# A change to a kernel

A Trainium2 kernel in raw Bass. Each change is traced through the code before it is run; then its result is given, and at the end why.

## The inputs

From the reference program:

~~~python
D_MODEL = 1024
BATCH = 1
SEQ = 256
DEPTH = 2
N_MIXERS = 2
N_POOL_LAYERS = (DEPTH + 1) // 2
N_ATTN_LAYERS = DEPTH // 2
ALPHA = (2.0 * DEPTH) ** 0.25
BETA = (8.0 * DEPTH) ** -0.25
LN_EPS = 1e-5
POOL_WINDOWS = (2, 4, 8, 16)
N_GROUPS = len(POOL_WINDOWS)
GROUP_W = D_MODEL // N_GROUPS
HEAD_DIM = 64
N_HEADS = D_MODEL // (2 * HEAD_DIM)
V_DIM = 2 * HEAD_DIM
D_ATTN = N_HEADS * V_DIM
Q_BLOCK = 128
NUM_BUCKETS = 32
MAX_EXACT = NUM_BUCKETS // 2
MAX_DISTANCE = 128
D_FF = ((int(math.ceil(8 * D_MODEL / 3)) + 255) // 256) * 256
DEPTH_2 = 1
N_HEADS_A = 8
N_HEADS_B = 8
D_A = N_HEADS_A * HEAD_DIM
D_B = N_HEADS_B * HEAD_DIM
N_IDX_HEADS = 8
IDX_DIM = 64
D_RNN = 512
N_RNN_BLOCKS = 8
RNN_BLOCK = D_RNN // N_RNN_BLOCKS
CONV_WIDTH = 4
LRU_C = 8.0
D_FF_2 = 4 * D_MODEL
MOBA_BLOCK = 256
MOBA_TOPK = 3
DSA_MAX_TOPK = 256
N_BUCKETS = 32
N_BRANCHES = 3
N_ATTN_HEADS = N_HEADS_A + N_HEADS_B
EPS = 1e-6
NEG = -1e30
D_IN = sum(IN_SPLITS)
_drawn_inputs = setup_inputs
def setup_inputs(seed=0):
    out = dict(first_inputs(seed))
    for name, value in second_inputs(seed + 1).items():
        if name != "x":
            out[name + "_2"] = value
    return out
def setup_inputs(seed=0):
    import zlib
    import numpy as np
    out = dict(_drawn_inputs(seed))
    spreads = {}
    factors = {'pool_scale': 4.373, 'subln_g': 5.042, 'b_r_2': 8.0, 'b_i_2': 6.576}
    for name, (base, spread) in spreads.items():
        noise = np.random.default_rng([zlib.crc32(name.encode()), seed]).standard_normal(out[name].shape)
        drawn = base * np.exp(spread * noise) if base else spread * noise
        out[name] = __import__('jax').numpy.asarray(drawn.astype(out[name].dtype))
    for name, factor in factors.items():
        out[name] = (out[name] * factor).astype(out[name].dtype)
    return out
~~~

## The kernel

This version passes the check below. Parts that the changes do not touch are left out, as marked.

~~~python
import math
from contextlib import ExitStack
import numpy as np
import concourse.bass as bass
from concourse import mybir
F32 = mybir.dt.float32
F32R = mybir.dt.float32r
ALU = mybir.AluOpType
ACT = mybir.ActivationFunctionType
P = 128
SEQ = 256
NT = SEQ // P
D = 1024
KT = D // P
# ... lines 15 to 19 left out
EPS = 1e-6
# ... lines 21 to 23 left out
HEADS = 8
# ... lines 25 to 30 left out
CT = D_RNN // P
# ... lines 32 to 65 left out
U_MLP = U_WO2 + 4
U_END = U_MLP + 2 * NCH2
# ... lines 68 to 71 left out
def lo_place(unit):
# ... lines 73 to 76 left out
    if U_MLP < unit < U_END - 1 and (unit - U_MLP) % 2:
# ... lines 78 to 81 left out
    if U_HEAD <= unit < U_HEAD + 8:
        return unit - U_HEAD
    if U_MOBA <= unit < U_MOBA + 4:
        return A_MOBA + unit - U_MOBA
    if U_DSA <= unit < U_DSA + 4:
        return A_DSA + unit - U_DSA
    return None
def mixer_turns():
    turns = []
    started, scored, applied = A_MOBA, A_MOBA, A_MOBA
    for unit in range(U_VA, U_GATE):
        apply = applied if applied < scored else None
        score = scored if scored < started else None
        applied += apply is not None
        scored += score is not None
        started += step_of(unit) is not None
        turns.append((unit, apply, score))
    assert applied == scored == started == A_END
    return turns
TURNS = mixer_turns()
# ... lines 102 to 107 stand in the diff
for _u in (*range(U_HEAD, U_HEAD + 8), *range(U_QI, U_KI + 1), *range(U_MOBA, U_GATE)):
    COPIED[_u] = len(COPIED)
CHUNKS = [(0, 0), (0, 1), (1, 0), (1, 1), (0, 2), (1, 2)]
ROWS = {}
_row = 0
for _name, _n in (("conv_b_2", 4), ("b_r_2", 4), ("b_i_2", 4), ("lru_lambda_2", 4), ("conv_w_2", 16),
                  ("subln_g", 1)):
    ROWS[_name] = (_row, _n)
    _row += _n
NROWS = _row
def buckets():
    rel = np.arange(384) - 127
    n = np.maximum(rel, 0)
    nf = np.maximum(n, 1).astype(np.float32)
    large = 16 + (np.log(nf / np.float32(16)) / np.float32(math.log(MAXD / 16)) * np.float32(16)).astype(np.int32)
    b = np.where(n < 16, n, np.minimum(large, NBUCK - 1))
    one = ((b[None] == np.arange(NBUCK)[:, None]) & (rel >= 0)[None]).astype(np.float32)
    mask = np.where(rel >= 0, 0.0, NEG).astype(np.float32)
    return np.concatenate([one, mask[None]])
def pool_matrices():
# ... lines 128 to 141 left out
def build(nc, t, out):
    with ExitStack() as ctx:
        def sb(name, shape, dt=F32):
            return ctx.enter_context(nc.sbuf_tensor(name, shape, dt))
        def sem(name):
            return ctx.enter_context(nc.semaphore(name))
# ... lines 148 to 151 left out
        x = sb("x_rows", [P, NT, D])
# ... lines 153 to 157 left out
        gb = sb("gb", [P, 3, D])
# ... lines 159 to 168 left out
        wi_s = sb("wi_s", [P, NT, IDX_HEADS])
        stats = sb("stats", [P, NT, 2, 6])
        mv = sb("mv", [P, NT, 2])
        vareps = sb("vareps", [P, 16])
        rstd = sb("rstd", [P, 16])
# ... lines 174 to 177 left out
        sumsq = sb("sumsq", [P, 2, HEADS])
# ... lines 179 to 200 left out
        nbuf = view(10240, NT, D)
        v1, o1 = view(0, NT, D), view(2048, NT, D)
# ... lines 203 to 205 left out
        v_a, v_b = view(0, NT, 512), view(1024, NT, 512)
# ... lines 207 to 213 left out
        head_scr, sq_scr = view(10240, NT, P), view(8192, NT, D)
        merged, sig, prod = view(0, KT, SEQ), view(2048, 4, SEQ), view(3072, 4, SEQ)
        banks8 = ctx.enter_context(nc.psum_tensor("bank", [P, 8, 512], F32))
        bank = [banks8[:, i, :] for i in range(8)]
# ... lines 218 to 235 left out
        x_in = [sem(f"x_in{i}") for i in range(NT)]
# ... lines 237 to 254 left out
        rows_done = sem("rows_done")
        v_link = sem("v_link")
        s_link = sem("s_link")
        var_ready = sem("var_ready")
        rstd_ready = sem("rstd_ready")
        ss_ready = sem("ss_ready")
# ... lines 261 to 286 left out
        applied = sem("applied")
        o_copied = sem("o_copied")
        o_squared = sem("o_squared")
        wi_turned = sem("wi_turned")
        dotted = sem("dotted")
        dots_relu = sem("dots_relu")
        dots_used = sem("dots_used")
        conv_ready = sem("conv_ready")
        ri_ready = sem("ri_ready")
        ri_act = sem("ri_act")
        ri_sig = sem("ri_sig")
        lru_act = sem("lru_act")
        lru_u2 = sem("lru_u2")
        lru_root = sem("lru_root")
        gelu_sq = sem("gelu_sq")
        gelu_z = sem("gelu_z")
        gelu_t = sem("gelu_t")
        yc_ready = sem("yc_ready")
        yc_rounded = sem("yc_rounded")
        y_ready = sem("y_ready")
        gate_act = sem("gate_act")
# ... lines 308 to 314 stand in the diff
            return slice(h * 512, (h + 1) * 512)
        def col(name, k=0):
            at = ROWS[name][0] + k
            return par[:, at:at + 1]
        SMALL = 16 * 4
        def cols(name, k):
            at = ROWS[name][0] + k
            return par[:, at:at + 4]
        def part(tile, slot, a):
            return tile[slot][:, :].rearrange("p (a b) -> p a b", a=a)
        def by_rows(w, k0, nk, c0, nc_):
            return w[k0 * P:(k0 + nk) * P, c0:c0 + nc_].rearrange("(k p) c -> p k c", p=P)
        def load(eng, unit, slot, parts, waits=True):
            if waits:
                eng.wait_ge(lo_done, unit - (SLOTS - 1))
            for dst, src in parts:
                eng.dma_start(dst, src).then_inc(raw_in[slot], 16)
        def halved(slot, src):
            a, b = src.shape[1:]
            dst = raw[slot][:, 0:a * b].rearrange("p (a b) -> p a b", a=a)
            return [(dst[:, h * a // 2:(h + 1) * a // 2, :], src[:, h * a // 2:(h + 1) * a // 2, :]) for h in (0, 1)]
# ... lines 336 to 341 left out
        def load_ffn(eng, f):
# ... lines 343 to 347 left out
            if u0 == 0:
                load_unit(eng, 2, by_rows(gate, 0, KT, CH, CH))
                load_unit(eng, 3, by_rows(up, 0, KT, CH, CH))
                load_unit(eng, 4, by_rows(down, 0, 2, 0, D))
# ... lines 352 to 360 left out
            load_unit(eng, u0 + 3 * NCH - 1, by_rows(down, DFF // P - 2, 2, 0, D))
        def load_mlp(eng):
# ... lines 363 to 374 left out
            load_unit(eng, U_END - 1, by_rows(down, DFF2 // P - 2, 2, 0, D))
        @block.sync
        def _(eng):
            eng.dma_start(pool_m, t["c_pool"]).then_inc(pool_m_in, 16)
            for i in range(NT):
# ... lines 380 to 383 left out
            def load_ln0():
                for r, name in enumerate(("ln_mix_g", "ln_mix_b")):
                    src = t[name].rearrange("a b -> (a b)")[0:D]
                    eng.dma_start(gb[:, r, :], src.partition_broadcast(P)).then_inc(ln0_in, 16)
# ... lines 388 to 390 left out
            for j in range(4):
                load_unit(eng, U_V + j, by_rows(w, 2 * j, 2, 2 * D, D))
            for h in range(HEADS):
                load_heads(eng, U_HEAD + h, w, h * VD, D + h * VD)
            for j in range(4):
                load_unit(eng, U_WO + j, by_rows(t["w_o"], 2 * j, 2, 0, D))
# ... lines 397 to 400 left out
            for j in range(2):
                load_unit(eng, U_QI + j, by_rows(w, 0, KT, O_QI + 256 * j, 256))
            load_unit(eng, U_KI, by_rows(w, 0, KT, O_KI, 72))
            for j in range(2):
                load_unit(eng, U_VB + j, by_rows(w, 4 * j, 4, O_VB, 512))
            for j in range(4):
                load_heads(eng, U_MOBA + j, w, O_QA + P * j, O_KA + P * j)
            for j in range(2):
                load_unit(eng, U_XC + j, by_rows(w, 0, KT, O_XC + 256 * j, 256))
            for j in range(4):
                load_heads(eng, U_DSA + j, w, O_QB + P * j, O_KB + P * j)
            for j in range(2):
                load_unit(eng, U_YC + j, by_rows(w, 0, KT, O_YC + 256 * j, 256))
            for c in range(6):
                of_half, b = CHUNKS[c]
                for j in range(2):
                    load_unit(eng, U_GATE + 3 * c + j, by_rows(w, 0, KT, O_GT + b * D + of_half * 512 + j * 256, 256))
                load_unit(eng, U_GATE + 3 * c + 2,
                          by_rows(t[("w_pa_2", "w_pb_2", "w_pc_2")[b]], 0, 4, of_half * 512, 512))
            for j in range(4):
                load_unit(eng, U_WO2 + j, by_rows(t["w_o_2"], 2 * j, 2, 0, D))
# ... lines 422 to 428 stand in the diff
        def mm(*a, **k):
            return nc.tensor.matmul(*a, skip_group_check=True, **k)
        def three(out_, w, w_rest, a, a_rest, start, stop):
            mm(out_, w, a, start=start, stop=False)
            mm(out_, w, a_rest, start=False, stop=False)
            return mm(out_, w_rest, a, start=False, stop=stop)
        def lo_part(slot, place, a):
            return lo_cells[slot][:, place:place + UW].rearrange("p (a b) -> p a b", a=a)
        def project(slot, outs, hi, lo, nk=KT, place=0):
            whi, wlo = part(w_hi, slot, nk), lo_part(slot, place, nk)
            for j, o in enumerate(outs):
                for k in range(nk):
                    c = slice(j * P, (j + 1) * P)
                    last = three(o, whi[:, k, c], wlo[:, k, c], hi[:, k, :], lo[:, k, :], k == 0, k == nk - 1)
            return last
        def apart(banks, w, cols, ks, first):
            for j, b in enumerate(banks):
                for k in ks:
                    last = mm(b[:, 0:cols], w[:, k, j * P:(j + 1) * P], x_both[:, k, 0:cols],
                              start=(first and k == 0), stop=(not first and k == KT - 1))
            return last
        def project_apart(slot, banks, place, narrow_first=False, between=None):
# ... lines 451 to 453 left out
            for n, (w, cols) in enumerate(turns):
                if n and between:
                    between()
                last = apart(banks, w, cols, range(KT), n == 0)
            return last
        def row_phase(eng, unit, rounds, begin):
            for j in range(begin, 2):
# ... lines 461 to 463 left out
                rows((unit + j) % SLOTS, acc, x_hi, x_lo, 2 * j, 2, D, False, False).then_inc(unit_done, 1)
# ... lines 465 to 467 left out
        def rows(slot, banks, hi, lo, k0, nk, width, first, final, tiles=range(NT), between=None, at=None):
            whi, wlo = (part(w, slot, nk) for w in (w_hi, w_lo))
            for i in tiles:
                for k in range(nk):
                    a, al = (v[:, k0 + k, i * P:(i + 1) * P] for v in (hi, lo))
                    start, stop = first and k == 0, final and k == nk - 1
                    cols = [slice(n * 512, (n + 1) * 512) for n in range(width // 512)]
# ... lines 475 to 478 left out
                    if between and k == (nk - 1 if at is None else at):
                        between()
# ... lines 481 to 489 left out
        def last_pair(eng, unit, first, second, ready=None, between=None):
            whi, wlo = (part(w, (unit + 1) % SLOTS, 2) for w in (w_hi, w_lo))
            hi, lo, k0 = second
            for i in range(NT):
                last = rows(unit % SLOTS, acc, *first, 2, D, False, False, (i,), None if i else between, 0)
# ... lines 495 to 500 left out
                for n in range(2):
                    c, tok = half(n), slice(i * P, (i + 1) * P)
                    for k in range(2):
                        last = three(acc[i][n], hi[:, k0 + k, tok], lo[:, k0 + k, tok], whi[:, k, c], wlo[:, k, c],
                                     False, k == 1)
                    if (i, n) != (NT - 1, 1):
                        last.then_inc(rows_done, 1)
            last.then_inc(unit_done, 1)
        def quarter_done(eng, phase, units, i, h):
            if (i, h) == (NT - 1, 1):
                eng.wait_ge(unit_done, units)
            else:
                eng.wait_ge(rows_done, 3 * phase + 2 * i + h + 1)
        acc = [[bank[0][:, :], bank[1][:, :]], [bank[2][:, :], bank[3][:, :]]]
# ... lines 515 to 530 left out
        def pe_pair(eng, p):
# ... lines 532 to 534 left out
            for h in range(2):
                for i in range(NT):
# ... lines 537 to 587 left out
        def pe_turn_hidden(eng, ready, count, b):
            eng.wait_ge(ready, count)
            for i in range(NT):
# ... lines 591 to 594 left out
        def pe_ffn(eng, f, ev, rounds, idle):
# ... lines 596 to 619 left out
            def down(i, unit, slot):
                eng.wait_ge(lo_done, unit + 1)
                eng.wait_ge(h_ready, i + (f * NCH + 1))
                rows(slot, acc, h_hi[0], h_lo[0], 0, 2, D, False, False).then_inc(unit_done, 1)
# ... lines 624 to 637 left out
        def pe_mlp(eng):
# ... lines 639 to 649 left out
            def down(i, unit, slot):
                eng.wait_ge(lo_done, unit + 1)
                eng.wait_ge(m_ready, i + 1)
                rows(slot, acc, h_hi[0], h_lo[0], 0, 2, D, False, False).then_inc(unit_done, 1)
            hi, lo = (part(w, U_MLP % SLOTS, KT) for w in (w_hi, w_lo))
            pe_norm(eng, 5, nbuf, ((0, 0), (0, 1)))
# ... lines 656 to 662 left out
            pe_norm(eng, 5, nbuf, ((1, 0), (1, 1)))
# ... lines 664 to 684 left out
            eng.wait_ge(lo_done, U_END - 1)
            eng.wait_ge(m_ready, NCH2 - 1)
            last_pair(eng, U_END - 2, (h_hi[0], h_lo[0], 0), (h_hi[1], h_lo[1], 0),
# ... lines 688 to 694 left out
        def pe_turn_probs(eng, a):
# ... lines 696 to 700 left out
            for m in range(1 if a < A_MOBA else 2):
                for b in range(3):
                    c = slice(b * P, (b + 1) * P)
                    last = nc.tensor.transpose(bank[6 + m][:, c], prob[:, m, c], ident[:, :])
            last.then_inc(turned, 1)
        def pe_score(eng, a, unit):
# ... lines 707 to 713 left out
            for m in range(2):
                s, r = bank[2 * (a % 2) + m], slice(m * DH, (m + 1) * DH)
# ... lines 716 to 718 left out
        def pe_apply(eng, a):
# ... lines 720 to 725 left out
            if a < A_MOBA:
                h = slice(a * VD, (a + 1) * VD)
# ... lines 728 to 730 left out
            else:
                v = v_a if a < A_DSA else v_b
                for m in range(2):
                    hd = 2 * ((a - A_MOBA) % 4) + m
                    o, h = bank[5][m * DH:(m + 1) * DH, :], slice(hd * DH, (hd + 1) * DH)
# ... lines 736 to 738 left out
        def pe_dots(eng, g):
            if g >= 1:
                eng.wait_ge(dots_relu, 2 * g)
            for m in range(2):
                r, s = slice(m * DH, (m + 1) * DH), bank[2 + m]
# ... lines 744 to 746 left out
        def pe_first_values(eng):
# ... lines 748 to 758 left out
            pe_norm(eng, MIX_NORM, nbuf, ((0, 0), (0, 1)))
# ... lines 760 to 766 left out
            pe_norm(eng, MIX_NORM, nbuf, ((1, 0), (1, 1)))
# ... lines 768 to 776 left out
        def pe_mixer(eng):
            score_unit = {step_of(u): u for u in range(U_QI, U_GATE)}
            for unit, apply, score_step in TURNS[2:]:
# ... lines 780 to 792 left out
                elif U_VB <= unit < U_MOBA:
# ... lines 794 to 796 left out
                    for i in range(NT):
# ... lines 798 to 801 left out
                        if (i, j) == (0, 0):
                            eng.wait_ge(proj_copied, COPIED[U_KI] + 1)
                            for n in range(NT):
# ... lines 805 to 814 left out
        def pe_gates(eng):
# ... lines 816 to 818 left out
            for c in range(CT):
                for e in range(2):
                    r = slice(e * DH, (e + 1) * DH)
# ... lines 822 to 846 left out
        def _(eng):
# ... lines 848 to 855 left out
            for h in range(2):
                mm(bank[h][:, :], warm, scale_rows[:, half(h)], start=True, stop=True)\
                    .then_inc(scale_spread, 1)
            eng.wait_ge(pool_m_in, 16)
            for i, (src, dst) in enumerate(((slice(0, P + REACH), 0), (slice(P + REACH, 2 * P + REACH), P))):
# ... lines 861 to 876 left out
            for i in range(NT):
                for g in range(NG):
# ... lines 879 to 884 left out
                    for k in range(2):
                        last = mm(acc[i][g // 2][:, (g % 2) * 256:(g % 2) * 256 + 256],
# ... lines 887 to 896 left out
            for i in range(NT):
                eng.wait_ge(x_rounded, 4 * V_NORM + 2 * i + 1)
                tile_parts(acc[i], whi, far_hi, 0, range(2), i, True)
                tile_parts(acc[i], wlo, far_hi, 0, range(2), i)
# ... lines 901 to 903 left out
                last = tile_parts(acc[i], whi, far_lo, 0, range(2), i)
            last.then_inc(unit_done, 1)
            for j in range(1, 4):
# ... lines 907 to 909 left out
                rows((U_V + j) % SLOTS, acc, far_hi, far_lo, 2 * j, 2, D, False, j == 3).then_inc(unit_done, 1)
            def open_tile(i):
                eng.wait_ge(logits_read, HEADS - 1 + i)
                for h in range(2):
                    last = mm(acc[i][h], o_hi[:, 0, 0:P], arena_h[:, 0:512], start=True, stop=True)
# ... lines 915 to 933 left out
            def wo_rows(j, i, between=None):
                return rows((U_WO + j) % SLOTS, acc, o_hi, o_lo, 2 * j, 2, D, False, False, (i,), between, 0)
# ... lines 936 to 962 left out
        def round_unit(eng, unit, slot, landed, fresh=False, indexer=False):
# ... lines 964 to 966 left out
            if indexer:
                for o, i in split_views(slot, indexer)[0]:
                    last = nc.scalar.activation(o, i, ACT.Copy)
                last.then_inc(hi_done, 2)
                return
            for h in range(2):
                c = slice(h * UW // 2, (h + 1) * UW // 2)
                nc.scalar.activation(w_hi[slot][:, c], raw[slot][:, c], ACT.Copy).then_inc(hi_done, 1)
        def rest_unit(eng, unit, slot, indexer=False, place=0):
# ... lines 976 to 980 left out
            for h in range(0 if indexer else 2):
                eng.wait_ge(hi_done, unit * 2 + (h + 1))
                c = slice(h * UW // 2, (h + 1) * UW // 2)
# ... lines 984 to 986 left out
        def s_split(eng, unit):
            if unit < U_END:
                round_unit(eng, unit, unit % SLOTS, 32 * (unit // SLOTS + 1), unit < SLOTS, unit == U_KI)
        def v_split(eng, unit):
            if unit < U_END:
                rest_unit(eng, unit, unit % SLOTS, unit == U_KI, lo_place(unit))
        def s_pair(eng, p):
            eng.wait_ge(n_turned, 4 * O_NORM + p + 1)
            nc.scalar.activation(o_hi[:, 2 * p:2 * p + 2, :], bank[7][:, :].rearrange("p (h t) -> p h t", h=2),
                                 ACT.Identity, scale=sub_gain[:, 0:1]).then_inc(x_rounded, 1)
        def s_seed_tile(eng, i, factor):
            for h in range(2):
                nc.scalar.activation(acc[i][h], x[:, i, half(h)], ACT.Copy, scale=factor).then_inc(seeded, 1)
        def s_round(eng, ev, i, h):
            count, b = quarter(ev, i, h)
            eng.wait_ge(n_turned, count)
            nc.scalar.activation(normed(ev)[0][:, 4 * h:4 * h + 4, i * P:(i + 1) * P],
                                 b[:, :].rearrange("p (k t) -> p k t", k=4), ACT.Copy).then_inc(x_rounded, 1)
        def s_rounds(eng, ev, tiles=range(NT)):
# ... lines 1006 to 1008 left out
        def s_seed(eng, n, factor):
            for i in range(NT):
                for h in range(2):
# ... lines 1012 to 1014 left out
                    nc.scalar.activation(acc[i][h], x[:, i, half(h)], ACT.Copy, scale=factor).then_inc(seeded, 1)
        def s_first_round(eng, n, b, rounded):
            eng.wait_ge(h_turned, n)
            nc.scalar.activation(h_hi[0], b[:, :].rearrange("p (a b) -> p a b", a=2), ACT.Copy).then_inc(rounded, 1)
        hidden_rows = ffn_h.rearrange("p (a b) -> p a b", a=2)
        def s_ffn(eng, f):
            u0 = U_FFN[f]
            def tanh_of(i):
                eng.wait_ge(gate_read, i + (f * NCH + 1))
                nc.scalar.activation(ffn_e.rearrange("p (a b) -> p a b", a=2), gate_sum, ACT.Tanh,
                                     scale=0.5).then_inc(tanh_done, 1)
            def first_tanh():
                eng.wait_ge(unit_done, u0 + 1)
                nc.scalar.activation(ffn_e, bank[0][:, :], ACT.Tanh, scale=0.5).then_inc(tanh_done, 1)
            def round_h(i, before, buf=0):
# ... lines 1030 to 1032 left out
                nc.scalar.activation(h_hi[buf], hidden_rows, ACT.Copy).then_inc(h_rounded, 1)
# ... lines 1034 to 1052 left out
        def s_mlp(eng):
            def round_h(i, before, buf=0):
# ... lines 1055 to 1057 left out
                nc.scalar.activation(h_hi[buf], hidden_rows, ACT.Copy).then_inc(m_rounded, 1)
# ... lines 1059 to 1080 left out
        def s_softmax(eng, a):
# ... lines 1082 to 1084 left out
            for m in range(2):
                for i, c in enumerate((slice(0, P), slice(P, 384))):
                    last = nc.scalar.activation(prob_e[:, m, c], logit[:, m, c], ACT.Exp, scale=-1.0,
                                                bias=nmax[:, m, i:i + 1], accum_out=zsum[:, m, i:i + 1])
            last.then_inc(exp_ready, 1)
        def s_out_step(eng, a):
            if a < A_MOBA:
# ... lines 1092 to 1094 left out
                for i in range(NT):
                    last = nc.scalar.activation(head_scr[:, i, :], o1[:, i, a * VD:(a + 1) * VD], ACT.Square,
                                                accum_out=sumsq[:, i, a:a + 1])
            else:
                eng.wait_ge(applied, a + 1)
                b, pr = (a - A_MOBA) // 4, (a - A_MOBA) % 4
                last = nc.scalar.activation(y_hi[:, b, pr, :], bank[5][:, 0:SEQ], ACT.Copy)
            last.then_inc(o_squared, 1)
        def s_copy_unit(eng, unit):
            eng.wait_ge(unit_done, unit + 1)
            both = bank[5 if unit in BANK5 else 4][:, :].rearrange("p (a b) -> p a b", a=2)
            if unit == U_KI:
                nc.scalar.activation(wi_t, bank[4][DH:KI_COLS, 0:SEQ], ACT.Copy)
                nc.scalar.activation(ki[0:DH, :], bank[4][0:DH, 0:SEQ], ACT.Copy)
                nc.scalar.activation(ki[DH:P, :], bank[4][0:DH, 0:SEQ], ACT.Copy).then_inc(proj_copied, 1)
# ... lines 1110 to 1118 left out
            nc.scalar.activation(dst, both, ACT.Copy).then_inc(proj_copied, 1)
        def s_dots(eng, g):
            if g == 0:
                eng.wait_ge(wi_turned, 1)
                nc.scalar.activation(wi_s[:, :, :],
                                     bank[5][:, 0:NT * IDX_HEADS].rearrange("p (a b) -> p a b", a=NT), ACT.Copy)
# ... lines 1125 to 1129 left out
        def s_mixer(eng):
            for unit, apply, score_step in TURNS:
                if apply is not None:
# ... lines 1133 to 1135 left out
                    for m in range(2):
                        last = nc.scalar.activation(prob_t[:, m, :], bank[6 + m][:, 0:384], ACT.Copy)
# ... lines 1138 to 1145 left out
                if unit in (U_VA + 1, U_VB + 1):
                    eng.wait_ge(unit_done, unit + 1)
                    v = v_a if unit < U_VB else v_b
                    for i in range(NT):
                        last = nc.scalar.activation(v[:, i, :], bank[i][:, :], ACT.Copy)
# ... lines 1151 to 1155 left out
        def s_merged(eng, h):
            eng.wait_ge(merged_ready, h + 1)
            nc.scalar.activation(x_hi[:, 4 * h:4 * h + 4, :], merged[:, 4 * h:4 * h + 4, :],
                                 ACT.Identity, scale=0.5).then_inc(merged_rounded, 1)
        def s_gates(eng):
            for c in range(6):
                for j in range(3):
                    s_split(eng, U_GATE + 3 * c + j + 2)
                    if (c, j) == (0, 0):
                        eng.wait_ge(ri_ready, 1)
                        for m, o, f, k in ((0, gr, ACT.Exp, -1.0), (1, gi, ACT.Tanh, 0.5)):
                            for n in range(CT):
                                for e in range(2):
                                    r, q = (slice(at * DH, (at + 1) * DH) for at in (e, m ^ e))
                                    src = bank[2 * e + n // 2][q, (n % 2) * 256:(n % 2) * 256 + 256]
                                    last = nc.scalar.activation(o[r, n, :], src, f, scale=k,
# ... lines 1172 to 1174 left out
                        for i in range(NT):
                            for h in range(2):
                                nc.scalar.activation(acc[i][h], x[:, i, half(h)], ACT.Copy).then_inc(seeded, 1)
                        eng.wait_ge(proj_copied, len(COPIED))
                        nc.scalar.activation(gl, yc, ACT.Square).then_inc(gelu_sq, 1)
                    if (c, j) == (1, 2):
                        eng.wait_ge(ri_sig, CT)
                        for n in range(CT):
                            nc.scalar.activation(rt[:, n, :], gr[:, n, :], ACT.Tanh, scale=lru_c[:, n:n + 1])
                            nc.scalar.activation(ra[:, n, :], gr[:, n, :], ACT.Exp, scale=lru_c[:, n:n + 1])
                            last = nc.scalar.activation(rq[:, n, :], gr[:, n, :], ACT.Exp,
                                                        scale=lru_c[:, CT + n:CT + n + 1])
                        last.then_inc(lru_act, 1)
                        eng.wait_ge(gelu_z, 1)
                        nc.scalar.activation(gl, gl, ACT.Tanh, scale=GELU_B).then_inc(gelu_t, 1)
                    if (c, j) == (2, 2):
                        eng.wait_ge(lru_u2, 1)
                        nc.scalar.activation(rt, rt, ACT.Sqrt, scale=-0.25).then_inc(lru_root, 1)
                    if (c, j) == (4, 0):
                        eng.wait_ge(yc_ready, 1)
                        nc.scalar.activation(y_hi[:, 2], yc, ACT.Copy).then_inc(yc_rounded, 1)
# ... lines 1196 to 1198 left out
                    if j < 2:
# ... lines 1200 to 1202 left out
                        nc.scalar.activation(sig[:, 2 * j:2 * j + 2, :],
                                             bank[4 + j][:, :].rearrange("p (a b) -> p a b", a=2),
                                             ACT.Tanh, scale=0.5).then_inc(gate_act, 1)
            s_merged(eng, 1)
        def s_rms(eng, n, tiles=range(NT)):
            for i in tiles:
                for h in range(2):
                    if n == 0:
                        eng.wait_ge(z_ready, 2 * i + h + 1)
                        src = x[:, i, half(h)]
                    else:
                        quarter_done(eng, 2 + n, U_MLP if n == 1 else U_END, i, h)
                        src = acc[i][h]
                    nc.scalar.activation(sq_scr[:, i, half(h)], src, ACT.Square,
                                         accum_out=sumsq[:, i, h:h + 1]).then_inc(ss_ready, 1)
        @block.scalar
        def _(eng):
# ... lines 1220 to 1227 left out
            nc.scalar.activation(nmax[:, 0, 0:1], minus_half[:, :], ACT.Copy)
            eng.wait_ge(x_in[0], 16)
            for h in range(2):
                eng.wait_ge(scale_copied, h + 1)
                nc.scalar.activation(acc[0][h], x[:, 0, half(h)], ACT.Copy, scale=ALPHA).then_inc(seeded, 1)
            for g in range(NG):
                eng.wait_ge(pooled, g + 1)
                nc.scalar.activation(pool_d[:, 2 * g:2 * g + 2, :], bank[4 + g][:, :].rearrange("p (a b) -> p a b", a=2),
                                     ACT.Copy).then_inc(pool_copied, 1)
# ... lines 1237 to 1240 left out
            nc.scalar.activation(par[:, :], bank[4][:, 0:NROWS], ACT.Copy).then_inc(small_read, 1)
            nc.scalar.activation(vec, bank[4][0:24, 64:448], ACT.Copy, scale=1.0 / SM).then_inc(small_read, 1)
# ... lines 1243 to 1254 left out
            nc.scalar.activation(sp[:, 2, :], sp[:, 1, :], ACT.Exp, scale=-1.0).then_inc(s_link, 1)
# ... lines 1256 to 1261 left out
            for i in range(NT):
                for h in range(2):
                    last = nc.scalar.activation(v1[:, i, h * 512:(h + 1) * 512], acc[i][h], ACT.Copy)
# ... lines 1265 to 1291 left out
            def scaled(i):
                eng.wait_ge(rstd_ready, 12 + 2 * i)
                for h in range(2):
                    eng.wait_ge(zg_ready, 2 * i + h + 1)
                    nc.scalar.activation(nbuf[:, i, half(h)], nbuf[:, i, half(h)], ACT.Identity,
                                         scale=rstd[:, i:i + 1]).then_inc(n_ready, 1)
            s_rms(eng, 0, (0,))
            scaled(0)
            s_rounds(eng, 4, (0,))
            s_split(eng, U_VA + 1)
            s_rms(eng, 0, (1,))
            scaled(1)
            s_rounds(eng, 4, (1,))
            s_mixer(eng)
            s_gates(eng)
            for j in range(3):
                s_split(eng, U_WO2 + j + 2)
            s_rms(eng, 1, (0,))
            s_split(eng, U_MLP + 1)
            s_rms(eng, 1, (1,))
            eng.wait_ge(unit_done, U_MLP)
# ... lines 1313 to 1318 stand in the diff
            def __call__(self, ins):
                self.n += 1
                ins.then_inc(self.s, 1)
                self.eng.wait_ge(self.s, self.n)
        V = nc.vector
        TILE_COLS = (slice(0, P), slice(P, 384))
        TABLE_COLS = (slice(P, SEQ), slice(0, SEQ))
        BACKWARDS = (slice(P - 1, None, -1), slice(SEQ - 1, None, -1))
        var_count = [0]
        def variance(out_cols, src, factor, eps):
            V.tensor_scalar(vareps[:, out_cols], src, factor, eps, ALU.mult, ALU.add).then_inc(var_ready, 1)
            var_count[0] += 1
            return var_count[0]
        def v_low(eng, ev, i, h):
            count, b = quarter(ev, i, h)
            eng.wait_ge(x_rounded, count)
            k, q = slice(4 * h, 4 * h + 4), slice(i * P, (i + 1) * P)
            src = b[:, :].rearrange("p (k t) -> p k t", k=4)
            hi, lo = normed(ev)
            V.tensor_tensor(lo[:, k, q], src, hi[:, k, q].bitcast(F32), ALU.subtract).then_inc(x_ready, 1)
        def v_pair_low(eng, p):
            eng.wait_ge(x_rounded, 4 * O_NORM + p + 1)
            h = slice(2 * p, 2 * p + 2)
            V.scalar_tensor_tensor(o_lo[:, h, :], bank[7][:, :].rearrange("p (h t) -> p h t", h=2), sub_gain[:, 0:1],
                                   o_hi[:, h, :].bitcast(F32), ALU.mult, ALU.subtract).then_inc(x_ready, 1)
        def v_statistics(eng, link, i, done):
            for h in range(2):
                done(i, h)
                ins = V.bn_stats(stats[:, i, h, :], acc[i][h])
            link(ins)
            link(V.bn_aggr(mv[:, i, :], stats[:, i, :, :]))
            return variance(slice(i, i + 1), mv[:, i, 1:2], 1.0, LN_EPS)
        def v_rows(eng, link, i, n, ready, between=None):
            for h in range(2):
                last = V.scalar_tensor_tensor(x[:, i, half(h)], acc[i][h], mv[:, i, 0:1], gb[:, 0, half(h)],
                                              ALU.subtract, ALU.mult)
            link(last)
            if between:
                between()
            eng.wait_ge(rstd_ready, n)
            for h in range(2):
                V.scalar_tensor_tensor(x[:, i, half(h)], x[:, i, half(h)], rstd[:, i:i + 1], gb[:, 1, half(h)],
                                       ALU.mult, ALU.add).then_inc(ready, 1)
        def v_layernorm(eng, link, ev, done, vectors, loaded, unit):
            n = v_statistics(eng, link, 0, done)
            eng.wait_ge(vectors, loaded)
            v_rows(eng, link, 0, n, n_ready)
            n = v_statistics(eng, link, 1, done)
            v_low(eng, ev, 0, 0)
            if ev == V_NORM:
                v_rows(eng, link, 1, n, n_ready)
                v_low(eng, ev, 1, 0)
                v_split(eng, unit)
                v_low(eng, ev, 0, 1)
                v_low(eng, ev, 1, 1)
                return
            v_low(eng, ev, 0, 1)
            v_rows(eng, link, 1, n, n_ready)
            v_low(eng, ev, 1, 0)
            v_low(eng, ev, 1, 1)
            if ev == 0:
                v_split(eng, 0)
            v_split(eng, unit)
        def v_merged_low(eng, h):
            eng.wait_ge(merged_rounded, h + 1)
# ... lines 1384 to 1393 stand in the diff
                src = acc[i][h] if in_psum else x[:, i, half(h)]
                V.scalar_tensor_tensor(nbuf[:, i, half(h)], src, rstd[:, i:i + 1], gb[:, row, half(h)],
                                       ALU.mult, ALU.mult).then_inc(n_ready, 1)
        def both_halves(o, b):
            return V.tensor_reduce(o, banks8[:, b:b + 2, :].rearrange("p a (h t) -> p a t h", h=2),
                                   mybir.AxisListType.X, ALU.add)
        def v_ffn(eng, f):
            u0 = U_FFN[f]
            def gate_total(i, gate_unit):
                eng.wait_ge(unit_done, gate_unit + 1)
                both_halves(gate_sum, 4).then_inc(gate_read, 1)
            def silu(i):
                eng.wait_ge(tanh_done, i + (f * NCH + 1))
                V.scalar_tensor_tensor(ffn_t, ffn_e, 1.0, gate_sum.rearrange("p a b -> p (a b)"), ALU.add,
                                       ALU.mult).then_inc(silu_done, 1)
            def hidden(i, up_unit, direct=None):
                eng.wait_ge(unit_done, up_unit + 1)
                total = direct
                if direct is None:
                    both_halves(up_sum, 6).then_inc(up_read, 1)
# ... lines 1414 to 1416 left out
                ins = V.scalar_tensor_tensor(ffn_h, ffn_t, 0.5, total, ALU.mult, ALU.mult)
# ... lines 1418 to 1427 left out
            V.scalar_tensor_tensor(ffn_t, ffn_e, 1.0, bank[0][:, :], ALU.add, ALU.mult).then_inc(gate_read, 1)
# ... lines 1429 to 1432 left out
            V.scalar_tensor_tensor(ffn_h, ffn_t, 0.5, bank[6][:, :], ALU.mult, ALU.mult).then_inc(product_done, 1)
# ... lines 1434 to 1456 left out
        def v_mlp(eng):
            def square(i, unit, fresh=False, final=False, b=4):
# ... lines 1459 to 1468 left out
                V.scalar_tensor_tensor(ffn_h, total, 0.0, other, ALU.max, ALU.mult).then_inc(sq_done, 1)
# ... lines 1470 to 1475 left out
            V.scalar_tensor_tensor(ffn_h, bank[4][:, :], 0.0, ffn_e, ALU.max, ALU.mult).then_inc(sq_done, 1)
# ... lines 1477 to 1500 left out
        def v_logits(eng, link, a):
# ... lines 1502 to 1504 left out
            if a >= A_DSA:
                for m in range(2):
                    last = V.tensor_tensor(logit[:, m, :], bank[2 * (a % 2) + m][:, 0:384], chosen, ALU.add)
                link(last)
            for m in range(2):
                slot = a if a < A_MOBA else 8 + 2 * (a - A_MOBA) + m if a < A_DSA else 2 * (a - A_DSA) + m
                for i in range(NT):
                    c = TILE_COLS[i]
                    src = logit[:, m, c] if a >= A_DSA else bank[2 * (a % 2) + m][:, c]
                    last = V.tensor_tensor_reduce(logit[:, m, c], src, table[:, slot, BACKWARDS[i]], -SM, 3e38,
                                                  ALU.add, ALU.min, nmax[:, m, i:i + 1])
            last.then_inc(logits_read, 1)
        def v_probs(eng, link, a):
# ... lines 1518 to 1521 left out
            if a < A_MOBA:
                link(V.tensor_scalar(rz[:, 1, :], rz[:, 1, :], neg_lam[:, 0:1], None, ALU.mult))
            for m in range(1 if a < A_MOBA else 2):
                for i, c in enumerate(TILE_COLS):
                    last = V.tensor_scalar(prob[:, m, c], prob_e[:, m, c], rz[:, m, i:i + 1], None, ALU.mult)
            if a < A_MOBA:
                link(last)
                for i, c in enumerate(TILE_COLS):
                    last = V.scalar_tensor_tensor(prob[:, 0, c], prob_e[:, 1, c], rz[:, 1, i:i + 1], prob[:, 0, c],
                                                  ALU.mult, ALU.add)
# ... lines 1532 to 1542 left out
        def v_dots(eng, link, g):
            for m in range(2):
                eng.wait_ge(dots_relu, 2 * g + m + 1)
                for i, c in enumerate(TILE_COLS):
                    w = wi_s[:, i, 2 * g + m:2 * g + m + 1]
                    if g == 0 and m == 0:
                        last = V.tensor_scalar(score[:, c], dots[:, m, c], w, None, ALU.mult)
                    else:
                        last = V.scalar_tensor_tensor(score[:, c], dots[:, m, c], w, score[:, c], ALU.mult, ALU.add)
                last.then_inc(dots_used, 1)
                eng.wait_ge(dots_used, 2 * g + m + 1)
            if g == 3:
                eng.wait_ge(causal_in, 16)
                for i, c in enumerate(TILE_COLS):
                    last = V.scalar_tensor_tensor(work[:, c], score[:, c], IDX_SCALE, causal[:, TABLE_COLS[i]],
                                                  ALU.mult, ALU.add)
# ... lines 1559 to 1566 left out
        def v_conv(eng, link, n):
# ... lines 1568 to 1570 left out
            link(V.tensor_scalar(o, xc[:, n, 3:259], col("conv_w_2", 12 + n), col("conv_b_2", n), ALU.mult, ALU.add))
            for tap in (2, 1, 0):
                ins = V.scalar_tensor_tensor(o, xc[:, n, tap:tap + 256], col("conv_w_2", 4 * tap + n), o,
                                             ALU.mult, ALU.add)
# ... lines 1575 to 1577 left out
        def v_mixer(eng, link):
            for unit, apply, score_step in TURNS:
# ... lines 1580 to 1591 left out
                if unit == U_MOBA - 2 + TOPK // 8:
                    link(V.tensor_scalar(chosen, work, -2e38, NEG, ALU.is_gt, ALU.mult))
# ... lines 1594 to 1597 left out
        def v_gates(eng, link):
            for c in range(6):
                half, b = CHUNKS[c]
                for j in range(3):
                    v_split(eng, U_GATE + 3 * c + j + 2)
                    if 3 * c + j < CT:
                        g = gr[:, 3 * c + j, :]
                        eng.wait_ge(ri_act, 1)
                        link(V.tensor_scalar(g, g, 1.0, None, ALU.add))
                        V.reciprocal(g, g).then_inc(ri_sig, 1)
                    if (c, j) == (1, 1):
                        eng.wait_ge(gelu_sq, 1)
                        link(V.tensor_scalar(gl, gl, GELU_A, 1.0, ALU.mult, ALU.add))
                        V.tensor_tensor(gl, gl, yc, ALU.mult).then_inc(gelu_z, 1)
                    if (c, j) == (1, 2):
                        eng.wait_ge(ri_act, 2)
                        link(V.scalar_tensor_tensor(gi, gi, 1.0, conv, ALU.add, ALU.mult))
                    if (c, j) == (2, 0):
                        eng.wait_ge(lru_act, 1)
                        link(V.scalar_tensor_tensor(rt, rq, 1.0, rt, ALU.add, ALU.mult))
                        V.tensor_scalar(rt, rt, -4.0 * ROOT_MIN, None, ALU.min).then_inc(lru_u2, 1)
                    if (c, j) == (2, 1):
                        eng.wait_ge(gelu_t, 1)
                        link(V.scalar_tensor_tensor(yc, gl, 1.0, yc, ALU.add, ALU.mult))
                    if (c, j) == (3, 0):
                        eng.wait_ge(lru_root, 1)
                        link(V.tensor_tensor(rt, rt, gi, ALU.mult))
                        for n in range(CT):
                            last = V.tensor_tensor_scan(gr[:, n, :], ra[:, n, :], rt[:, n, :], 0.0, ALU.mult, ALU.add)
                        link(last)
                    if (c, j) == (3, 1):
                        V.scalar_tensor_tensor(yc, yc, 0.5, gr, ALU.mult, ALU.mult).then_inc(yc_ready, 1)
# ... lines 1630 to 1634 left out
                    if j == 2:
                        eng.wait_ge(unit_done, U_GATE + 3 * c + 3)
                        m = merged[:, 4 * half:4 * half + 4, :]
                        o = m if b == 0 else prod
                        eng.wait_ge(gate_act, 2 * c + 2)
                        for n in range(2):
                            last = V.scalar_tensor_tensor(
                                o[:, 2 * n:2 * n + 2, :], sig[:, 2 * n:2 * n + 2, :], 1.0,
                                bank[6 + n][:, :].rearrange("p (a b) -> p a b", a=2), ALU.add, ALU.mult)
                        last.then_inc(p_read, 1)
                        eng.wait_ge(p_read, c + 1)
                        if b:
                            ins = V.tensor_tensor(m, m, prod, ALU.add)
# ... lines 1648 to 1652 left out
        def _(eng):
# ... lines 1654 to 1657 left out
            for h in range(2):
                eng.wait_ge(scale_spread, h + 1)
                V.tensor_copy(gb[:, 2, half(h)], bank[h][:, :]).then_inc(scale_copied, 1)
            eng.wait_ge(scale_copied, 2)
            for h in range(2):
                eng.wait_ge(pool_w_in[h], 16)
                w = pool_w[:, 2 * h:2 * h + 2]
                scale = gb[:, 2, half(h)].rearrange("p (g d) -> p g d", g=2).unsqueeze(2).broadcast_to([P, 2, 2, 256])
                V.tensor_tensor(w, w, scale, ALU.mult).then_inc(pool_scaled, 1)
# ... lines 1667 to 1670 left out
            link(V.tensor_scalar(sp[:, 0, :], lam, -1.0, None, ALU.mult))
            V.tensor_tensor(sp[:, 1, :], sp[:, 0, :], lam, ALU.max).then_inc(v_start, 1)
            b0 = ROWS["b_r_2"][0]
            for m, k in ((0, -1.0), (1, 0.5)):
                V.tensor_scalar(gate_b[:, 4 * m:4 * m + 4], par[:, b0 + 4 * m:b0 + 4 * m + 4], k, None, ALU.mult)
            V.tensor_scalar(sub_gain[:, :], col("subln_g"), 1.0 - LAMBDA_INIT, None, ALU.mult).then_inc(v_start, 1)
            v_layernorm(eng, link, V_NORM, lambda i, h: quarter_done(eng, 0, U_V, i, h), gb_in, 16 * 3, U_V + 1)
# ... lines 1678 to 1681 left out
            link(V.scalar_tensor_tensor(sp[:, 0, :], sp[:, 0, :], 0.0, sp[:, 3, :], ALU.max, ALU.add))
            for k in range(2):
                V.tensor_scalar(lru_c[:, k * CT:(k + 1) * CT], sp[:, 0, :], -LRU_C * (k + 1), None, ALU.mult)
# ... lines 1685 to 1692 left out
            by_head = [v[:, 0:2 * HEADS].rearrange("p (i h) -> p i h", i=NT) for v in (vareps, rstd)]
            def v_pair_variance(p):
                eng.wait_ge(o_squared, 2 * p + 2)
                g = slice(2 * p, 2 * p + 2)
                V.tensor_scalar(by_head[0][:, :, g], sumsq[:, :, g], 1.0 / VD, LN_EPS,
                                ALU.mult, ALU.add).then_inc(var_ready, 1)
                var_count[0] += 1
                return var_count[0]
            def v_pair_rows(p, n):
                eng.wait_ge(rstd_ready, n)
                eng.wait_ge(o_copied, 2 * p + 2)
                o = o1[:, :, 2 * p * VD:(2 * p + 2) * VD].rearrange("p i (h v) -> p i h v", h=2)
                r = by_head[1][:, :, 2 * p:2 * p + 2].unsqueeze(3).broadcast_to([P, NT, 2, VD])
                V.tensor_tensor(o, o, r, ALU.mult).then_inc(n_ready, 1)
# ... lines 1707 to 1738 left out
            v_layernorm(eng, link, 3, lambda i, h: quarter_done(eng, 1, U_FFN[1], i, h), gb_in, 16 * 5,
                        U_FFN[1] + 1)
            v_ffn(eng, 1)
            ffn_done = lambda i, h: quarter_done(eng, 2, U_VA, i, h)
            def with_gain(i, h):
                V.tensor_tensor(nbuf[:, i, half(h)], x[:, i, half(h)], gb[:, 2, half(h)], ALU.mult)\
# ... lines 1745 to 1752 left out
            rms_variance(eng, link, 0, 0)
# ... lines 1754 to 1756 left out
                v_low(eng, 4, 0, 1)
            v_rows(eng, link, 1, n, z_ready, tile0_low)
            for h in range(2):
                eng.wait_ge(z_ready, 3 + h)
                with_gain(1, h)
            rms_variance(eng, link, 0, 1)
            v_low(eng, 4, 1, 0)
            v_low(eng, 4, 1, 1)
            v_split(eng, U_VA + 1)
            v_mixer(eng, link)
            v_gates(eng, link)
            v_merged_low(eng, 1)
            for j in range(3):
                v_split(eng, U_WO2 + j + 2)
            eng.wait_ge(gb_in, 16 * 9)
            v_rms_rows(eng, 0, rms_variance(eng, link, 1, 0), 1, True)
            n_rms = rms_variance(eng, link, 1, 1)
            v_low(eng, 5, 0, 0)
            v_rms_rows(eng, 1, n_rms, 1, True)
            v_low(eng, 5, 0, 1)
            v_low(eng, 5, 1, 0)
# ... lines 1778 to 1788 stand in the diff
            def load_gb(*names_layers):
                for name, k, r in names_layers:
                    src = t[name].rearrange("a b -> (a b)")[k * D:(k + 1) * D]
                    eng.dma_start(gb[:, r, :], src.partition_broadcast(P)).then_inc(gb_in, 16)
            done = [0, 0]
            def ln_root():
                at = slice(done[1], done[1] + 1)
                eng.wait_ge(var_ready, done[0] + 1)
                G.tensor_tensor(rstd[:, at], vareps[:, at], minus_half[:, :], ALU.pow).then_inc(rstd_ready, 1)
                done[0] += 1
            def ln_roots():
                for i in range(NT):
                    done[1] = i
                    ln_root()
            G.memset(warm, 1.0).then_inc(set_done, 1)
            G.memset(scale_rows, 0.0).then_inc(rows_clear, 1)
            G.memset(ones, 1.0).then_inc(set_done, 1)
            G.memset(opener.bitcast(F32), 1.0).then_inc(set_done, 1)
            G.memset(minus_half[:, :], -0.5).then_inc(set_done, 1)
            eng.wait_ge(set_done, 4)
# ... lines 1809 to 1813 left out
            G.tensor_tensor(lprod, lp[:, 0:4:2], lp[:, 1:4:2], ALU.mult).then_inc(lam_prod, 1)
# ... lines 1815 to 1830 left out
            for m, name in enumerate(("w_r_2", "w_i_2")):
                for e in range(2):
                    r = slice(e * DH, (e + 1) * DH)
                    to = slice((m ^ e) * DH, (m ^ e) * DH + DH)
# ... lines 1835 to 1838 left out
            for p in range(4):
                v, r = (a[:, 0:2 * HEADS].rearrange("p (i h) -> p i h", i=NT)[:, :, 2 * p:2 * p + 2]
                        for a in (vareps, rstd))
                eng.wait_ge(var_ready, done[0] + 1)
                G.tensor_tensor(r, v, minus_half[:, 0:1].unsqueeze(2).broadcast_to([P, NT, 2]), ALU.pow)\
                    .then_inc(rstd_ready, 1)
# ... lines 1845 to 1853 left out
            for i in range(NT):
# ... lines 1855 to 1863 left out
def kernel(**inputs):
# ... lines 1865 to 1884 left out
    out = nc.dram_tensor("out", (SEQ, D), F32, kind="ExternalOutput").ap()
    build(nc, rows_of, out)
    r = run_bass_kernel_spmd(nc, [arrays], core_ids=[0])
    return r.results[0]["out"].reshape(1, SEQ, D)
~~~

## The check

Each version is built for the chip and then run in the instruction-level simulator with its race detector on. The run must end, and the outputs must be finite and agree with the reference within bounds. A version can fail by a data race, a semaphore race, a deadlock, NaN or inf, wrong values, a read of memory that it has not written, or a refusal by the build. The simulator fills memory that was never written with NaN and refuses most reads of bytes that still belong to an earlier tile.

## Change 1, to the kernel above

~~~diff
--- before.py
+++ after.py
@@ -102,6 +102,7 @@
 HEAD_TURNS = [(U_HEAD + i if i < 8 else None, i - 2 if i >= 2 else None, i - 1 if 1 <= i <= 8 else None)
               for i in range(10)]
 V_NORM, O_NORM, MIX_NORM = 1, 2, 4
+ROOTS = 18
 SHIFT = 48
 KI_COLS = DH + IDX_HEADS
 COPIED = {}
@@ -308,7 +309,9 @@
         p_read = sem("p_read")
         merged_ready = sem("merged_ready")
         merged_rounded = sem("merged_rounded")
+        gained = sem("gained")
         out_ready = sem("out_ready")
+        last_ready = sem("last_ready")
         stored = sem("stored")
         block = ctx.enter_context(nc.Block())
         def half(h):
@@ -422,7 +425,10 @@
             load_mlp(eng)
             for i in range(NT):
                 for h in range(2):
-                    eng.wait_ge(out_ready, 2 * i + h + 1)
+                    if (i, h) == (NT - 1, 1):
+                        eng.wait_ge(last_ready, 1)
+                    else:
+                        eng.wait_ge(out_ready, 2 * i + h + 1)
                     eng.dma_start(out[i * P:(i + 1) * P, half(h)], x[:, i, half(h)]).then_inc(stored, 16)
             eng.wait_ge(stored, 2 * 16 * NT)
             eng.wait_ge(vec_out, 16)
@@ -1313,6 +1319,11 @@
             s_rounds(eng, 5)
             s_mlp(eng)
             s_rms(eng, 2)
+            eng.wait_ge(gained, 2 * NT)
+            eng.wait_ge(rstd_ready, ROOTS)
+            i = NT - 1
+            nc.scalar.activation(x[:, i, half(1)], nbuf[:, i, half(1)], ACT.Copy, scale=rstd[:, i:i + 1])\
+                .then_inc(last_ready, 1)
         class Link:
             def __init__(self, eng, s):
                 self.eng, self.s, self.n = eng, s, 0
@@ -1384,10 +1395,16 @@
             k = slice(4 * h, 4 * h + 4)
             V.scalar_tensor_tensor(x_lo[:, k, :], merged[:, k, :], 0.5, x_hi[:, k, :].bitcast(F32),
                                    ALU.mult, ALU.subtract).then_inc(x_ready, 2)
-        def rms_variance(eng, link, n_rms, i):
+        def rms_variance(eng, link, n_rms, i, between=None):
+            eng.wait_ge(ss_ready, 4 * n_rms + 2 * i + 1)
+            link(V.tensor_scalar(sumsq[:, i, 2:3], sumsq[:, i, 0:1], D * EPS, None, ALU.add))
+            if between:
+                between()
             eng.wait_ge(ss_ready, 4 * n_rms + 2 * i + 2)
-            link(V.tensor_tensor(sumsq[:, i, 2:3], sumsq[:, i, 0:1], sumsq[:, i, 1:2], ALU.add))
-            return variance(slice(i, i + 1), sumsq[:, i, 2:3], 1.0 / D, EPS)
+            V.tensor_scalar(vareps[:, i:i + 1], sumsq[:, i, 1:2], sumsq[:, i, 2:3], 1.0 / D,
+                            ALU.add, ALU.mult).then_inc(var_ready, 1)
+            var_count[0] += 1
+            return var_count[0]
         def v_rms_rows(eng, i, n, row, in_psum):
             eng.wait_ge(rstd_ready, n)
             for h in range(2):
@@ -1778,11 +1795,17 @@
             v_low(eng, 5, 1, 1)
             v_split(eng, U_MLP + 1)
             v_mlp(eng)
+            def with_last_gain(i, h):
+                V.tensor_tensor(nbuf[:, i, half(h)], acc[i][h], gb[:, 0, half(h)], ALU.mult).then_inc(gained, 1)
             for i in range(NT):
-                eng.wait_ge(rstd_ready, rms_variance(eng, link, 2, i))
-                for h in range(2):
-                    V.scalar_tensor_tensor(x[:, i, half(h)], acc[i][h], rstd[:, i:i + 1], gb[:, 0, half(h)],
-                                           ALU.mult, ALU.mult).then_inc(out_ready, 1)
+                n = rms_variance(eng, link, 2, i, lambda: with_last_gain(i, 0))
+                with_last_gain(i, 1)
+                eng.wait_ge(gained, 2 * i + 2)
+                eng.wait_ge(rstd_ready, n)
+                for h in range(NT - i):
+                    V.tensor_scalar(x[:, i, half(h)], nbuf[:, i, half(h)], rstd[:, i:i + 1], None, ALU.mult)\
+                        .then_inc(out_ready, 1)
+            assert n == ROOTS
         @block.gpsimd
         def _(eng):
             G = nc.gpsimd
~~~

### Trace

1. The diff, hunk by hunk.
- `ROOTS = 18`, a constant.
- New semaphores `gained` and `last_ready`.
- Sync: the store of quarter (1,1) waits on `last_ready >= 1` instead of `out_ready >= 4`.
- ScalarE tail: waits `gained >= 4` and `rstd_ready >= 18`, then copies `nbuf[:, 1, half(1)]` to `x[:, 1, half(1)]` with scale `rstd[:, 1:2]`.
- `rms_variance`: two `ss_ready` waits, a `between` hook, a new formula on `sumsq[:, i, 0:3]` and `vareps`.
- VectorE tail: `with_last_gain` reads `acc[i][h]` (banks 0 to 3) and `gb[:, 0]`, writes `nbuf`, increments `gained`; `x` is then written from `nbuf`, `NT - i` halves per tile.

2. The formula. Old: (s0 + s1)/D + EPS. New: `sumsq[:, i, 2:3]` = s0 + D·EPS, then `tensor_scalar(..., sumsq[:, i, 1:2], sumsq[:, i, 2:3], 1.0 / D, add, mult)` = (s1 + s0 + D·EPS)/D. The two are equal up to rounding. The operands are one fp32 SBUF pointer scalar and one immediate, all starting at partition 0. `link` orders the write of column 2 before its read. `var_count` still rises once per call.

3. `ss_ready` counts. `s_rms` increments once per (i, h), four per norm. For n_rms = 2, (0,0) gives 9, (0,1) gives 10, (1,0) gives 11 and (1,1) gives 12. The waits `4*n_rms + 2*i + 1` and `+ 2` are 9, 10 for tile 0 and 11, 12 for tile 1. For n_rms = 0 they are 1, 2 and 3, 4. Each first wait covers `sumsq[:, i, 0:1]`, each second covers column 1. One engine increments the semaphore, so the counts are unambiguous.

4. Is `ROOTS` right? `scaled(i)` waits `rstd_ready >= 12 + 2 * i`, which looks like 12 and 14 rather than consecutive numbers. The VectorE order resolves it: the layernorm statistics of tile 0 take 11, `rms_variance(0, 0)` takes 12, the statistics of tile 1 (the `n` passed to `v_rows(eng, link, 1, n, z_ready, ...)`) take 13, and `rms_variance(0, 1)` takes 14. Ten come before: three layernorms of two and four pair variances. Norm 1 takes 15 and 16, norm 2 takes 17 and 18. `assert n == ROOTS` holds with 18.

5. PSUM banks. `acc = [[bank0, bank1], [bank2, bank3]]`. The Trainium skill, "PSUM — Partial Sum Buffer", states that two engines on one bank and quadrant collide even when both only read. Does a new VectorE read meet ScalarE's `Square` or a matmul?
- `with_last_gain(0,0)` reads bank 0 after `ss_ready >= 9`: the `Square` on bank 0 is complete, and it followed `quarter_done`, whose `rows_done` increment sits on the last matmul of that bank. ScalarE is at most on bank 1 or later.
- `with_last_gain(0,1)` reads bank 1 after the wait for 10.
- (1,0) reads bank 2 after 11, (1,1) reads bank 3 after 12.
In `last_pair`, tile 1's matmuls go to `acc[1]` only, so banks 0 and 1 see no later write. The instruction has one PSUM input and one SBUF input, within VectorE's limit of one. No bank is shared at any of the four points.

6. The lambda captures `i`, but `between()` is called inside the same trip, so it sees 0 and then 1.

7. Writing `nbuf`: who else holds those bytes? `nbuf = view(10240, NT, D)` spans elements 10240 to 12288, and `sq_scr = view(8192, NT, D)` spans 8192 to 10240, if `view` counts elements from its first argument; `v1, o1` at 0 and 2048 with the same shape agree with that. ScalarE's running `Square` writes therefore do not touch `nbuf`. `head_scr` shares offset 10240 but belongs to the first attention. The previous readers of `nbuf` are `pe_norm(eng, 5, nbuf, ...)` in `pe_mlp`. These come before `last_pair` on TensorE. The Trainium skill, "TensorE: Matmul & The Clock Gate", states that matmuls start and end in program order and that a transpose is a matmul. So `rows_done`, then `ss_ready >= 9`, orders those reads before the first new write. The earlier VectorE writes of `nbuf` are ordered through `n_ready` into the same chain. The placement of the MLP scratch (`ffn_h`, `ffn_e`, `h_hi`, `h_lo`) is left out; `h_hi[1]` and `h_lo[1]` are still read by tile 1's matmuls when `nbuf[:, 0]` is written. `pe_mlp` issues matmuls between its two `pe_norm(eng, 5, nbuf, ...)` calls, so `nbuf` is live into the MLP, but the printed lines do not settle the placement.

8. Reads of `nbuf` on VectorE. Tile 0: `gained` goes 1, 2, and `wait_ge(gained, 2)` precedes both reads. Tile 1: 3, 4, with the wait for 4. The same-engine read-after-write carries a semaphore each time. Every half is written before it is read.

9. `gb[:, 0]` is now read after `ss_ready >= 9` instead of after `rstd_ready >= 17`. Is the final gain already there? The printed wait is `eng.wait_ge(gb_in, 16 * 9)` on VectorE before norm 1. Counting loads: 16·3 at `V_NORM`, 16·5 at layernorm 3, two more for the last layernorm gives 7, and two more gives 9, the norm-1 gain in row 1 and the final gain in row 0. A DMA is ordered to a reader by its completion semaphore, and the removed block held only the `rstd_ready` wait, which GpSimd's `pow` increments. The GpSimd lines that issue the loads are left out. On the printed lines the `16 * 9` wait covers both the old and the new position.

10. `vareps` and `rstd`. The write of `vareps[:, 0:1]` for number 17 follows the earlier waits on `rstd_ready` 15 and 16 in `v_rms_rows`, so the `pow` that read it has finished. The write of `sumsq[:, i, 2:3]` is disjoint from the accumulator columns 0 and 1. Tile 1's root goes to `rstd[:, 1:2]`, separate from the column tile 0 is using.

11. Output writes and stores. `range(NT - i)` gives h = 0, 1 for tile 0 and h = 0 for tile 1, so `out_ready` reaches 1, 2, 3. Sync waits 1, 2, 3 and then `last_ready >= 1`. ScalarE writes `x[:, 1, half(1)]` after `gained >= 4` and `rstd_ready >= 18`, while VectorE writes the disjoint `x[:, 1, half(0)]`; they share only a read of `rstd` in SBUF. Earlier readers of `x` lie before the MLP. The value is acc·gain·rstd, the old product reordered.

12. A cycle? ScalarE's new waits come after all four `ss_ready` increments. VectorE needs only those, its own `v_link` and `gained`, and GpSimd's roots, which need `var_ready`. Nothing waits on `last_ready` except Sync.

13. Build. `ACT.Copy` with a pointer `scale` is new; the printed pointer-scale uses are `Identity`, `Tanh` and `Exp`. The Trainium skill, "ScalarE activation tables: per-element evaluation and per-set limits", says scale may be a per-partition pointer whichever table is read, and that Copy gets its own operand handling in the compiler back end. No bias is passed here. Two semaphores are added to the list.

14. Weighing. No fault was found on the printed lines. The riskiest new access is the early read of `acc[i][0]` beside ScalarE's work on the next bank, closed by `eng.wait_ge(ss_ready, 4 * n_rms + 2 * i + 1)`. Residual risks, all only possible: an overlap of `nbuf` with MLP scratch or a late `gb` load in omitted lines (a race), then a refusal of Copy with a pointer scale. The forecast is a pass.

Verdict before the run: it passes the check (chance of passing: 80 in 100).

### Result

The version passed the check. It also gave the right result on a Trainium2 chip.

## Why change 1 passed

A near version failed with a data race:

~~~text
PsumBankConflict: PSUM bank conflict (core 0): Activation READ(bank) and the earlier DVE READ(bank) both use PSUM bank 0, partitions 0-31, and nothing orders them: the earlier instruction is DVE instruction #941 and engine Activation is only synchronized with DVE instructions through #940.
Prior Instruction I-7413 : DVE TensorTensor wait:S[rows_done]>=13 out=[dt.float32@arena_set+10240:[[13728, 128], [1, 512]]] in=[dt.float32@bank_set:[[4096, 128], [1, 512]], dt.float32@gb_set:[[3072, 128], [1, 512]]] op=AluOpType.mult  update:S[gained]++1
[cut]
~~~

From that version to this one:

~~~diff
--- before.py
+++ after.py
@@ -1396,7 +1396,9 @@
             V.scalar_tensor_tensor(x_lo[:, k, :], merged[:, k, :], 0.5, x_hi[:, k, :].bitcast(F32),
                                    ALU.mult, ALU.subtract).then_inc(x_ready, 2)
-        def rms_variance(eng, link, n_rms, i):
+        def rms_variance(eng, link, n_rms, i, between=None):
             eng.wait_ge(ss_ready, 4 * n_rms + 2 * i + 1)
             link(V.tensor_scalar(sumsq[:, i, 2:3], sumsq[:, i, 0:1], D * EPS, None, ALU.add))
+            if between:
+                between()
             eng.wait_ge(ss_ready, 4 * n_rms + 2 * i + 2)
             V.tensor_scalar(vareps[:, i:i + 1], sumsq[:, i, 1:2], sumsq[:, i, 2:3], 1.0 / D,
@@ -1794,9 +1796,9 @@
             v_split(eng, U_MLP + 1)
             v_mlp(eng)
+            def with_last_gain(i, h):
+                V.tensor_tensor(nbuf[:, i, half(h)], acc[i][h], gb[:, 0, half(h)], ALU.mult).then_inc(gained, 1)
             for i in range(NT):
-                for h in range(2):
-                    quarter_done(eng, 4, U_END, i, h)
-                    V.tensor_tensor(nbuf[:, i, half(h)], acc[i][h], gb[:, 0, half(h)], ALU.mult).then_inc(gained, 1)
-                n = rms_variance(eng, link, 2, i)
+                n = rms_variance(eng, link, 2, i, lambda: with_last_gain(i, 0))
+                with_last_gain(i, 1)
                 eng.wait_ge(gained, 2 * i + 2)
                 eng.wait_ge(rstd_ready, n)
~~~

The weakest place is VectorE's new read of `acc[i][h]` in `with_last_gain`, since ScalarE's `Square` in `s_rms` reads the same banks 0 to 3. The deciding rule is the one that step 5 cites: two engines on one bank and quadrant at once collide, reads against reads included.

Each VectorE read here waits for ScalarE to finish that bank. `between()` stands after `eng.wait_ge(ss_ready, 4 * n_rms + 2 * i + 1)`, which is 9 for bank 0 and 11 for bank 2. `with_last_gain(i, 1)` stands after the `+ 2` wait, 10 for bank 1 and 12 for bank 3. The `Square` carries the `ss_ready` increment itself.

The near version guarded the product only with `quarter_done(eng, 4, U_END, i, h)`. For (0, 0) that is `rows_done` at 3·4 + 1 = 13, the `wait:S[rows_done]>=13` of I-7413, the product that writes offset 10240 and increments `gained`. The message is cut before it names ScalarE's instruction; in the printed `s_rms` the `Square` of `acc[0][0]` waits on that same count, so both reads are released onto bank 0 unordered. In the kernel before the change the product stood behind `rstd_ready`, which follows `ss_ready` through `var_ready`. No chip run of the near version is shown.

The trace in hindsight. Step 5 decided it: it asked whether a new VectorE read meets ScalarE's `Square` on one bank and closed each bank with `ss_ready` 9, 10, 11 and 12, the order the near version lacked. Step 9's tally of `gb_in` loads (7, then 9, with the final gain among them) was a guess on left-out lines; steps 4, 7 and 11 also leaned on left-out lines. The result settles the open doubts: `assert n == ROOTS` held at 18, Copy with a pointer `scale` built and gave right values on the chip, and the detector found no race on `nbuf` or `gb[:, 0]`.

To carry over. When a VectorE read of a PSUM accumulator is moved earlier, check that it is ordered against ScalarE's read of the same bank, not only against the matmul that fills it. Two readers released by the same producer count are not ordered with each other by that count alone.
